# Transformer trunk: NSA, stick-breaking, convolution and MoBA mixers, each followed by MLP

A Trainium2 kernel in Tile, and a series of changes to it. Each change is traced through the code, then its result is given.

The kernel carries a residual `xr` of 256 tokens by 1024 features in SBUF through four mixers (`nsa`, `stick`, `conv`, `moba`), each followed by `mlp`. Weights arrive through `rawp`, are split into high and low parts in `hlp`, and TensorE accumulates three products per step in PSUM banks, in `nsa` those of tags "A" and "C"; there tag "B" serves transposes and scores. In `nsa`, `chunk(0)` to `chunk(5)` project queries, keys, values and gates, and `transpose_to` queues closures in `waiting`, which `proj` pops at the steps in `TURNS` and `flush()` empties. `compress` builds the compressed keys and values, and `attend` runs `scores` one unit ahead of `mix`, which writes `oT`. Dependencies between engines come from tracked tile accesses, and tiles of one tag take the pool's slots in the order of their first writes.

## The inputs

The reference program's inputs, by name, type and shape:

~~~text
x: float32 [1, 256, 1024]
attn_norm: float32 [4, 1024]
mlp_norm: float32 [4, 1024]
mlp_w_up: float32 [4, 1024, 4096]
mlp_w_down: float32 [4, 4096, 1024]
nsa_w_in: float32 [1, 1024, 2584]
nsa_q_norm: float32 [1, 128]
nsa_k_norm: float32 [1, 3, 128]
nsa_cmp_pos: float32 [1, 2, 32, 128]
nsa_w_cmp: float32 [1, 2, 32, 128, 128]
nsa_w_out: float32 [1, 1024, 1024]
sb_w_in: float32 [1, 1024, 3072]
sb_w_out: float32 [1, 1024, 1024]
conv_w_in: float32 [1, 1024, 2048]
conv_dw_w: float32 [1, 31, 1024]
conv_dw_b: float32 [1, 1024]
conv_ln_g: float32 [1, 1024]
conv_ln_b: float32 [1, 1024]
conv_w_out: float32 [1, 1024, 1024]
moba_w_in: float32 [1, 1024, 3072]
moba_q_norm: float32 [1, 128]
moba_k_norm: float32 [1, 128]
moba_w_out: float32 [1, 1024, 1024]
~~~

## The kernel

This version passes the check below. Parts that the changes do not touch are left out, as marked.

~~~python
import math
from contextlib import ExitStack
import numpy as np
import concourse.bass as bass
import concourse.tile as tile
from concourse import mybir
from concourse._compat import with_exitstack
F32 = mybir.dt.float32
F32R = mybir.dt.float32r
AF = mybir.ActivationFunctionType
ALU = mybir.AluOpType
AX = mybir.AxisListType
P = 128
S = 256
D = 1024
NT = S // P
KT = D // P
DFF = 4096
NH = 8
DH = 128
EPS = 1e-6
SCALE = DH ** -0.5
NEG = -1e30
CW = 31
NEG_SUM = -1e20
HU = 144
CONV_PLAN = (
# ... lines 28 to 30 left out
    (("stack", 3),),
    (("stack", 4), ("fetch", 0)),
    (("stack", 5), ("fetch", 1), ("pe", 0), ("taps", 4)),
    (("stack", 6), ("fetch", 2), ("pe", 1), ("taps", 5), ("pe", 2), ("taps", 6), ("split", 0)),
    (("stack", 7), ("fetch", 3), ("rows", 0), ("rows", 1), ("pe", 3), ("taps", 7), ("pe", 4), ("rows", 2), ("rows", 3),
     ("pe", 5), ("split", 1), ("pe", 6), ("rows", 4), ("rows", 5), ("pe", 7), ("rows", 6), ("rows", 7)),
)
FILL = 11
EARLY = 2
LATE = 8
STEPS = ((0, 1), (1, 1), (2, 2), (4, 2), (6, 2))
TURNS = (6,)
UNITS = ((4, 0), (4, 1)) + tuple((h, t) for t in range(2) for h in range(5, 8))
M1 = 3
LAG = 1
UPF = 2
FIRST = 4
NSA_CHUNKS = (
    [("kc", 0), ("kc", 1), ("vc", 0), ("vc", 1)],
    [("ks", 0), ("ks", 1), ("kw", 0), ("kw", 1)],
    [("q", 0), ("q", 1), ("q", 2), ("q", 3)],
    [("vs", 0), ("vw", 0), ("gates", 0)],
    [("vs", 1), ("vw", 1), ("q", 4)],
    [("q", 5), ("q", 6), ("q", 7)],
)
NSA_BASE = {"q": 0, "kc": 1024, "vc": 1280, "ks": 1536, "vs": 1792, "kw": 2048, "vw": 2304, "gates": 2560}
# ... lines 57 to 59 left out
def trunk(ctx: ExitStack, tc: tile.TileContext, A: dict, out: bass.AP):
    nc = tc.nc
    const = ctx.enter_context(tc.tile_pool(name="const", bufs=1))
    rawp = ctx.enter_context(tc.tile_pool(name="rawp", bufs=3))
    hlp = ctx.enter_context(tc.tile_pool(name="hlp", bufs=8))
    act = ctx.enter_context(tc.tile_pool(name="act", bufs=2))
    sm = ctx.enter_context(tc.tile_pool(name="sm", bufs=4))
    ps = ctx.enter_context(tc.tile_pool(name="ps", bufs=2, space=bass.MemoryType.PSUM))
    def bank(tag, name):
        return ps.tile([P, 512], F32, tag=tag, bufs=4 if tag == "B" else 2, name=name)
    def start_norm(i):
        n = Norm()
        n.g = gains[:, i]
        n.xT = act.tile([P, KT, 2, NT, P], F32R, tag="aT", name="xT")
        n.s2 = act.tile([P, S], F32, tag="s2", name="s2")
        return n
    def split(hi, lo, src):
        a = nc.scalar.copy(hi, src)
        return a, nc.vector.tensor_sub(lo, src, hi.bitcast(F32))
    def prep(n, m):
        gain_split(n, m)
        squares(n, m)
    def gain_split(n, m):
        hi = n.xT[:, m, 0].rearrange("p t c -> p (t c)")
        lo = n.xT[:, m, 1].rearrange("p t c -> p (t c)")
        nc.scalar.mul(hi, xr[:, m], n.g[:, m:m + 1])
        nc.vector.scalar_tensor_tensor(lo, xr[:, m], n.g[:, m:m + 1], hi.bitcast(F32), op0=ALU.mult, op1=ALU.subtract)
    def squares(n, m):
        if m == 0:
            nc.scalar.activation(n.s2, xr[:, m], AF.Square)
        else:
            sq = act.tile([P, S], F32, tag="sq", name="sq")
            nc.scalar.activation(sq, xr[:, m], AF.Square)
            nc.vector.tensor_add(n.s2, n.s2, sq)
    def token_stats(n, tag):
        o = bank(tag, "ms")
        for t in range(NT):
            nc.tensor.matmul(o[:, 2 * t:2 * t + 2], lhsT=n.s2[:, t * P:(t + 1) * P], rhs=mean[:, 0:2], start=t == 0,
                             stop=t == NT - 1, skip_group_check=True)
        n.me = sm.tile([P, NT], F32, tag="nme", name="nme")
        nc.vector.tensor_scalar(n.me, o[:, 0:2 * NT].rearrange("p (t c) -> p t c", c=2)[:, :, 0], EPS, None,
                                op0=ALU.add)
    def finish(m, o, n):
        nc.vector.tensor_add(xr[:, m], xr[:, m], o)
        prep(n, m)
    def rstd(n):
        r = sm.tile([P, NT], F32, tag="rstd", name="rstd")
        nc.gpsimd.tensor_tensor(r, n.me, nhalf[:, :NT], op=ALU.pow)
        return [r[:, t:t + 1] for t in range(NT)]
    def broadcast_rows(dst, cols, tag):
        o = bank(tag, "bc")
        for t in range(NT):
            nc.tensor.matmul(o[:, t * P:(t + 1) * P], lhsT=cols[t].to_broadcast([P, P]), rhs=ident, start=t == 0,
                             stop=t == NT - 1, skip_group_check=True)
        if dst is None:
            return o
        nc.scalar.copy(dst, o[:, :S])
    def piece(src, n, parts, before=None, raw=None):
        w = n // parts
        loaded = raw is not None
        if not loaded:
            raw = rawp.tile([P, 2048], F32, tag="raw", name="raw")
# ... lines 122 to 124 left out
        for i in range(parts):
            wh = hlp.tile([P, 1024], F32R, tag="wh", name="wh")
            wl = hlp.tile([P, 1024], F32R, tag="wl", name="wl")
# ... lines 128 to 140 left out
        return got
    def col_chunk(w, off, width, before=None, halves=(0, 1), raw=None):
        views = []
        for half in halves:
            n = 4 * width
            for wh, wl in piece(w[:, off + half * n:off + (half + 1) * n], n, 2, before, None if half else raw):
                for k in range(2):
                    views.append((wh[:, k * width:(k + 1) * width], wl[:, k * width:(k + 1) * width]))
        return views
    waiting = []
    def flush():
        while waiting:
            waiting.pop(0)()
    def mm3(o, aT, kt, t, w, first, last):
        wh, wl = w
        nc.tensor.matmul(o, lhsT=aT[:, kt, 0, t, :], rhs=wh, start=first, stop=False)
        nc.tensor.matmul(o, lhsT=aT[:, kt, 0, t, :], rhs=wl, start=False, stop=False)
        nc.tensor.matmul(o, lhsT=aT[:, kt, 1, t, :], rhs=wh, start=False, stop=last)
    def proj(aT, views, width, tags):
        os_ = [bank(tag, "proj") for tag in tags]
        for kt in range(KT):
            if kt in TURNS and waiting:
                waiting.pop(0)()
            for t in range(NT):
                mm3(os_[t][:, :width], aT, kt, t, views[kt], kt == 0, kt == KT - 1)
        return os_
# ... lines 167 to 175 left out
    def mm3_T(o, w, aT, kt, first, last):
        wh, wl = w
        nc.tensor.matmul(o, lhsT=wh, rhs=aT[:, kt, 0], start=first, stop=False, skip_group_check=True)
        nc.tensor.matmul(o, lhsT=wh, rhs=aT[:, kt, 1], start=False, stop=False, skip_group_check=True)
        nc.tensor.matmul(o, lhsT=wl, rhs=aT[:, kt, 0], start=False, stop=last, skip_group_check=True)
    class Acc:
        def __init__(self):
            self.b = {}
        def add(self, m, w, aT, kt, first, last):
            if m // 2 not in self.b:
                self.b[m // 2] = bank("AC"[m // 4], f"acc{m // 2}")
            fs = slice(m * P, (m + 1) * P)
            mm3_T(self.tile(m), (w[0][:, fs], w[1][:, fs]), aT, kt, first and m % 2 == 0, last)
        def tile(self, m):
            return self.b[m // 2][:, (m % 2) * S:(m % 2 + 1) * S]
    class Out:
        def __init__(self, aT, w, n, early=4):
            self.aT, self.n = aT, n
            self.w, self.src, self.raws = [], w, {}
            self.acc = Acc()
            if early:
                self.load(range(early))
        def load(self, parts):
            for i in parts:
                self.w += piece(self.src[:, i * 2048:(i + 1) * 2048], 2048, 2, raw=self.raws.get(i))
        def fetch(self, i, eng):
            self.raws[i] = rawp.tile([P, 2048], F32, tag="raw", name="raw")
            eng.dma_start(self.raws[i], self.src[:, i * 2048:(i + 1) * 2048])
        def go(self, kts, ms):
            last = KT - 1 in kts
            pairs = [(m, kt) for m in ms for kt in kts] if last else [(m, kt) for kt in kts for m in ms]
            for m, kt in pairs:
                self.acc.add(m, self.w[kt], self.aT, kt, kt == 0, kt == KT - 1)
                if kt == KT - 1:
                    finish(m, self.acc.tile(m), self.n)
    def mlp(i, n, nxt_i, side=None, raw=None):
        with tc.tile_pool(name=f"mlp{i}", bufs=2) as mp:
# ... lines 213 to 217 left out
            rinv = sm.tile([P, NT], F32, tag="rinv", name="rinv")
            if final:
                xs = [mp.tile([P, D], F32, tag=f"xs{t}", bufs=1, name=f"xs{t}") for t in range(NT)]
            def stats():
                token_stats(n, "B")
                nc.vector.reciprocal(rinv, n.me)
                if final:
                    for t in range(NT):
                        for c in range(2):
                            pt = bank("B", "xt")
                            for k in range(4):
                                nc.tensor.transpose(pt[:, k * P:(k + 1) * P], xr[:, 4 * c + k, t * P:(t + 1) * P],
                                                    ident)
                            nc.scalar.copy(xs[t][:, c * 512:(c + 1) * 512], pt)
            def add(t, h):
                y = mp.tile([P, 512], F32, tag="y", name="y")
                moved = nc.scalar.mul(y, rows[t, h], rinv[:, t:t + 1])
                def go():
                    pt = bank("A", "yT")
                    for k in range(4):
                        nc.tensor.transpose(pt[:, k * P:(k + 1) * P], y[:, k * P:(k + 1) * P], ident)
                    x = xr[:, 4 * h:4 * h + 4, t * P:(t + 1) * P]
                    nc.vector.tensor_add(x, x, pt.rearrange("p (a b) -> p a b", b=P))
                    if t == NT - 1:
                        for k in range(4):
                            gain_split(nxt, 4 * h + k)
                waiting.append(go)
                return moved
            def up(j):
                v = col_chunk(A[f"up{i}"], j * 4096, 512, raw=None if j else raw)
                s = mp.tile([P, 4, S], F32, tag="s", name="s")
                os_ = []
                for f in range(4):
# ... lines 251 to 253 left out
                    b = mp.tile([P, S], F32, tag="b", name="b")
                    nc.scalar.copy(b, o[:, S:])
                    nc.vector.tensor_add(s[:, f], o[:, :S], b)
                q = mp.tile([P, 4, S], F32, tag="q", name="q")
                nc.vector.scalar_tensor_tensor(q, s, 0.0, s, op0=ALU.max, op1=ALU.mult)
                u = mp.tile([P, 4, 2, NT, P], F32R, tag="u", name="u")
# ... lines 260 to 290 left out
            for j in range(9):
# ... lines 292 to 295 left out
                if j >= 1:
                    down(j - 1)
                    if side is not None:
                        side(j - 1)
            return nxt
    def gain_tables(eng, G, tabs, gains, gsw, n):
        st = rawp.tile([P, 2048], F32, tag="raw", name="tabs")
        g = st[:, :2 * n * DH].rearrange("p (i n d) -> p i n d", i=2, n=n)
        for i, a in enumerate((gains, gsw)):
            nc.sync.dma_start(g[:, i], bass.AP(tensor=a.tensor, offset=a.offset, ap=[[0, P], [DH, n], [1, DH]]))
        cs = st[:, 1024:].rearrange("p (t q i d) -> p t q i d", t=NT, q=2, i=2)
        nc.sync.dma_start(cs, tabs)
        for t in range(NT):
            for i in range(2):
                eng.tensor_tensor(G[:, t, i, 0], g[:, i, 0], cs[:, t, 0, i], op=ALU.mult)
                eng.tensor_tensor(G[:, t, i, 1:], g[:, i, 1:],
                                        cs[:, t, 1, i][:, None, :].to_broadcast([P, n - 1, DH]), op=ALU.mult)
    def swapped(a, nh):
        return bass.AP(tensor=a.tensor, offset=a.offset + 64, ap=[a.ap[0], [DH, nh], [-64, 2], [1, 64]])
    def head_sum(pool, v, nh, me, ss):
        sq = pool.tile([P, 4, DH], F32, tag="t2", bufs=3, name="sq")
        nc.scalar.activation(sq[:, :nh], v, AF.Square)
        nc.vector.tensor_reduce(ss, sq[:, :nh], axis=AX.X, op=ALU.add)
        nc.vector.tensor_scalar(ss, ss, me, None, op0=ALU.add)
    def head_scale(pool, v, nh, me, dst):
        ss = sm.tile([P, 4], F32, tag="ss", name="ss")
        head_sum(pool, v, nh, me, ss[:, :nh])
        nc.gpsimd.tensor_tensor(dst, ss[:, :nh], nhalf[:, :nh], op=ALU.pow)
    def head_scales(pool, os_, nh, he, joint=True):
        ss = sm.tile([P, NT, 4], F32, tag="ss2", name="ss2")
        got = []
        for t in range(NT):
            head_sum(pool, os_[t][:, :nh * DH].rearrange("p (h d) -> p h d", d=DH), nh, he[t], ss[:, t, :nh])
            if not joint:
                r = sm.tile([P, 4], F32, tag="rs", name="rs")
                nc.gpsimd.tensor_tensor(r[:, :nh], ss[:, t, :nh], nhalf[:, :nh], op=ALU.pow)
                got.append(r)
        if joint:
            rs = sm.tile([P, NT, 4], F32, tag="rs8", name="rs8")
            nc.gpsimd.tensor_tensor(rs[:, :, :nh], ss[:, :, :nh], nhalf[:, None, :nh].to_broadcast([P, NT, nh]),
                                    op=ALU.pow)
            got = [rs[:, t] for t in range(NT)]
        return got
    def rope(pool, src, nh, g1, g2, shape4=None):
        m1 = pool.tile([P, 4, DH], F32, tag="m1", bufs=M1, name="m1")
        m2 = pool.tile([P, 4, DH], F32, tag="t2", bufs=3, name="m2")
        v = src.rearrange("p (h d) -> p h d", d=DH)
        if shape4 is None:
            nc.vector.tensor_tensor(m1[:, :nh], v, g1, op=ALU.mult)
            nc.vector.tensor_tensor(m2[:, :nh].rearrange("p h (a b) -> p h a b", b=64), swapped(src, nh),
                                    g2.rearrange("p h (a b) -> p h a b", b=64), op=ALU.mult)
        else:
            for i in range(2):
                h2 = slice(2 * i, 2 * i + 2)
                nc.vector.tensor_tensor(m1[:, h2], v[:, h2], g1[i], op=ALU.mult)
                nc.vector.tensor_tensor(m2[:, h2].rearrange("p h (a b) -> p h a b", b=64),
                                        swapped(src[:, 2 * i * DH:], 2),
                                        g2[i].rearrange("p h (a b) -> p h a b", b=64), op=ALU.mult)
        nc.vector.tensor_add(m1[:, :nh], m1[:, :nh], m2[:, :nh])
        return m1
    def normed(pool, src, nh, rs):
        v = src.rearrange("p (h d) -> p h d", d=DH)
        qn = pool.tile([P, 4 * DH], F32, tag="t2", bufs=3, name="qn")
        nc.vector.tensor_tensor(qn[:, :nh * DH].rearrange("p (h d) -> p h d", d=DH), v,
                                rs[:, :nh, None].to_broadcast([P, nh, DH]), op=ALU.mult)
        return qn[:, :nh * DH]
    def head_eps(n):
        got = []
        for t in range(NT):
            e = sm.tile([P, 1], F32, tag="heps", name="heps")
            nc.vector.tensor_scalar(e, n.me[:, t:t + 1], DH * EPS, None, op0=ALU.mult)
            got.append(e)
        return got
    def nsa(n, first):
        aT = n.xT
        nxt = start_norm(4)
        with tc.tile_pool(name="nsa", bufs=1) as sp:
            G = sp.tile([P, NT, 2, 4, DH], F32, name="G")
            mks = sp.tile([P, 256], F32, name="mks")
            mk = sp.tile([P, 256], F32R, name="mk")
            diag2 = mk[:, None, :P].to_broadcast([P, 2, P])
            posT = sp.tile([P, 2, 32], F32, name="posT")
            qT = sp.tile([P, NH, S], F32, name="qT")
            kcat = sp.tile([P, 2, 544], F32, name="kcat")
            vv = sp.tile([P, NT, 2, 2, DH], F32, name="vv")
            gates = sp.tile([P, NT, NH, 3], F32, name="gates")
            rq = sp.tile([P, NT, NH], F32, name="rq")
            nrq = sp.tile([P, NT, NH], F32, name="nrq")
            vcmp = sp.tile([P, DH], F32, name="vcmp")
            wcmp = [sp.tile([P, P], F32, name=f"wcmp{i}") for i in range(3)]
            quarters = sp.tile([P, 32], F32, name="quarters")
            oT = act.tile([P, KT, 2, NT, P], F32R, tag="aT", name="oT")
            with tc.tile_pool(name="nsw", bufs=2) as wp:
                he, rx, nrx = [], [], []
                def stats():
                    token_stats(n, "B")
                    he.extend(head_eps(n))
                    rx.extend(rstd(n))
                    for t in range(NT):
                        r_ = sm.tile([P, 1], F32, tag="nrx", name="nrx")
                        nc.vector.tensor_scalar(r_, rx[t], -1.0, None, op0=ALU.mult)
                        nrx.append(r_)
                def transpose_to(dsts, srcs):
                    def go():
                        pt = bank("B", "pt")
                        for i, s_ in enumerate(srcs):
                            nc.tensor.transpose(pt[:, i * P:(i + 1) * P], s_, ident)
                        for d_, (a, b) in dsts:
                            v = pt[:, a * P:b * P].rearrange("p (a b) -> p a b", b=P)
                            if len(d_.shape) == 4:
                                v = v.rearrange("p a (n r) -> p a n r", r=16)
                            nc.scalar.copy(d_, v)
                    waiting.append(go)
                def queries(t, src, h0, nh):
                    v = src.rearrange("p (h d) -> p h d", d=DH)
                    head_scale(wp, v, nh, he[t], rq[:, t, h0:h0 + nh])
                    r = rope(wp, src, nh, G[:, t, 0, 0:1].to_broadcast([P, nh, DH]),
                             G[:, t, 1, 0:1].to_broadcast([P, nh, DH]))
                    nc.vector.tensor_scalar(nrq[:, t, h0:h0 + nh], rq[:, t, h0:h0 + nh], -1.0, None, op0=ALU.mult)
                    transpose_to([(qT[:, h0:h0 + nh, t * P:(t + 1) * P], (0, nh))], [r[:, h] for h in range(nh)])
                kcT = wp.tile([P, 2, 16, 36], F32, tag="kcT", bufs=1, name="kcT")
                ahead = []
                offs = [0]
                for heads in NSA_CHUNKS:
                    offs.append(offs[-1] + 8 * sum(24 if m == "gates" else DH for m, _ in heads))
                def chunk(ci):
                    width = (offs[ci + 1] - offs[ci]) // 8
                    if ci == 0:
                        views = col_chunk(A["nsa_w"], 0, width, first)
                        for m in range(KT):
                            squares(n, m)
                        ahead.extend(col_chunk(A["nsa_w"], offs[1], width, None, (0,)))
                        gain_tables(nc.vector, G, A["rope"], A["nsa_gain"], A["nsa_gsw"], 4)
                    elif ci == 1:
                        views = ahead + col_chunk(A["nsa_w"], offs[1], width, None, (1,))
                    else:
                        views = col_chunk(A["nsa_w"], offs[ci], width)
                    os_ = proj(aT, views, width, "AC")
                    for t in range(NT):
                        o = os_[t]
                        ts_ = slice(t * P, (t + 1) * P)
                        if not he:
                            stats()
                        if t == 0 and ci < 2:
                            rs = head_scales(wp, os_, 2 + 2 * ci, he)
                        if ci == 0:
                            kn = normed(wp, o[:, :256], 2, rs[t])
                            r = rope(wp, kn, 2, G[:, t, 0, 1:2].to_broadcast([P, 2, DH]),
                                     G[:, t, 1, 1:2].to_broadcast([P, 2, DH]))
                            vc = wp.tile([P, 2, DH], F32, tag="vc", name="vc")
                            nc.scalar.mul(vc, o[:, 256:].rearrange("p (a b) -> p a b", b=P), rx[t])
                            cols = [kcT[:, kv, :, 1 + 16 * t:17 + 16 * t].rearrange("p r (n g) -> p g n r", g=2)
                                    for kv in range(2)]
                            transpose_to([(cols[0], (0, 2)), (cols[1], (2, 4))],
                                         [r[:, 0], r[:, 1], vc[:, 0], vc[:, 1]])
                        elif ci == 1:
                            kn = normed(wp, o, 4, rs[t])
                            g1, g2 = ([G[:, t, i, 2 + k:3 + k].to_broadcast([P, 2, DH]) for k in range(2)]
                                      for i in range(2))
                            r = rope(wp, kn, 4, g1, g2, True)
                            base = 288 * t
                            transpose_to([(kcat[:, :, base:base + P], (0, 2)),
                                          (kcat[:, :, base + P:base + 2 * P], (2, 4))], [r[:, h] for h in range(4)])
                        elif ci == 2:
                            queries(t, o, 0, 4)
                        elif ci == 5:
                            queries(t, o[:, :384], 5, 3)
                        else:
                            g = ci - 3
                            nc.scalar.mul(vv[:, t, :, g], o[:, :256].rearrange("p (a b) -> p a b", b=P), rx[t])
                            if ci == 3:
                                gt = gates[:, t].rearrange("p a b -> p (a b)")
                                nc.scalar.activation(gt, o[:, 256:280], AF.Exp, scale=nrx[t])
                                nc.vector.tensor_scalar(gt, gt, 1.0, None, op0=ALU.add)
                            else:
                                queries(t, o[:, 256:384], 4, 1)
                def tables():
                    nc.sync.dma_start(mks, A["nsa_mask"])
                    nc.vector.tensor_copy(mk, mks)
                    nc.gpsimd.tensor_copy(identr, ident)
                    nc.sync.dma_start(posT, A["nsa_pos"])
                    nc.sync.dma_start(quarters, A["cmp_sum"])
                    nc.gpsimd.memset(kcT[:, :, :, 34:36], 0.0)
                    for z in [vcmp] + wcmp:
                        nc.gpsimd.memset(z, 0.0)
                    nc.gpsimd.tensor_copy(kcT[:, :, :, 0:34:33], posT.rearrange("p k (a r) -> p k r a", a=2))
                def compress(kv):
                    pc = bank("B", "pc")
                    for hf in range(2):
                        raw = rawp.tile([P, 2048], F32, tag="raw", name="rawc")
                        nc.sync.dma_start(raw, A["nsa_cmp"][:, kv, hf * 2048:(hf + 1) * 2048])
                        for k in range(16):
                            r, a = divmod(k, 2)
                            j = 64 * a + 32 * (r % 2)
                            nc.tensor.matmul(pc[j:j + 32, :DH], lhsT=kcT[:, kv, 8 * hf + r, 3 * a:3 * a + 32],
                                             rhs=raw[:, k * DH:(k + 1) * DH], start=hf == 0 and r < 2,
                                             stop=hf == 1 and r >= 6, skip_group_check=True)
                    if kv == 0:
                        flush()
                    part = wp.tile([P, DH], F32, tag="part", name="part")
                    nc.scalar.copy(part, pc[:, :DH])
                    pt = bank("B", "pt")
                    if kv == 0:
                        nc.tensor.matmul(pt[:, :32], lhsT=part, rhs=quarters, start=True, stop=True)
                        for g in range(2):
                            nc.scalar.copy(kcat[:, g, 256:288], pt[:, :32])
                    else:
                        nc.tensor.matmul(pt[:32, :DH], lhsT=quarters, rhs=part, start=True, stop=True)
                        nc.scalar.copy(vcmp[:32], pt[:32, :DH])
                def scores(h, t):
                    g = h // 4
                    w = (1 + t) * P
                    q = qT[:, h, t * P:(t + 1) * P]
                    r_, nr = rq[:, t, h:h + 1], nrq[:, t, h:h + 1]
                    mx = sm.tile([P, 3], F32, tag="mx", name="mx")
                    if t == 0:
                        s0 = bank("B", "sc")
                        nc.tensor.matmul(s0[:, 256:288], lhsT=identr, rhs=mk[:, P + 32 * g:][:, :32],
                                         start=True, stop=False, skip_group_check=True)
                        nc.tensor.matmul(s0[:, :256], lhsT=identr, rhs=diag2, start=False, stop=False,
                                         skip_group_check=True)
                        nc.tensor.matmul(s0[:, :288], lhsT=q, rhs=kcat[:, g, :288], start=False, stop=True,
                                         skip_group_check=True)
                        nc.vector.tensor_reduce(mx[:, 0:2], s0[:, :256].rearrange("p (a b) -> p a b", b=P),
                                                axis=AX.X, op=ALU.max)
                        views = [s0[:, :P], s0[:, P:256], s0[:, 256:288]]
                    else:
                        kb = kcat[:, g]
                        views = []
# ... lines 525 to 542 left out
                    nm = sm.tile([P, 3], F32, tag="nm", name="nm")
                    nc.vector.tensor_scalar(nm, mx, NEG_SUM, nr, op0=ALU.max, op1=ALU.mult)
                    pr = wp.tile([P, 544], F32, tag="pr", bufs=4, name="pr")
                    sums = sm.tile([P, 3], F32, tag="sums", name="sums")
# ... lines 547 to 549 left out
                    co = sm.tile([P, 3], F32, tag="co", name="co")
# ... lines 551 to 557 left out
                def mix(h, t, pr):
                    g = h // 4
                    nb = 1 + t
                    w = nb * P
                    pp = bank("C", "pp")
                    for i in range(2 * nb):
                        nc.tensor.transpose(pp[:, i * P:(i + 1) * P], pr[:, i * P:(i + 1) * P], ident)
                    PT = wp.tile([P, 4, P], F32, tag="PT", bufs=3, name="PT")
                    nc.scalar.copy(PT[:, :2 * nb], pp[:, :2 * w].rearrange("p (a b) -> p a b", b=P))
                    po = bank("C", "po")
                    nc.tensor.transpose(po[:32, :P], pr[:, 2 * w:2 * w + 32], ident)
                    PTc = wcmp[0]
                    wcmp.append(wcmp.pop(0))
                    nc.scalar.copy(PTc[:32], po[:32, :P])
                    ov = po[:, P:256]
                    for k in range(2 * nb):
                        nc.tensor.matmul(ov, lhsT=vv[:, k % nb, k // nb, g], rhs=PT[:, k], start=k == 0, stop=False)
                    nc.tensor.matmul(ov, lhsT=vcmp, rhs=PTc, start=False, stop=True)
                    split(oT[:, h, 0, t], oT[:, h, 1, t], ov)
                def attend(units, first=None):
                    held = []
                    for i, (h, t) in enumerate(units):
                        if first and i in first:
                            first[i]()
                        held.append((h, t, scores(h, t)))
                        if i >= LAG:
                            mix(*held.pop(0))
                    for u in held:
                        mix(*u)
                chunk(0)
                tables()
                chunk(1)
                chunk(2)
                chunk(3)
                compress(0)
                attend([(h, t) for t in range(NT) for h in range(4)], {1: lambda: compress(1)})
                chunk(4)
                chunk(5)
                attend(UNITS, {1: lambda: waiting.pop(0)(), 2: flush})
                o = Out(oT, A["nsa_wo"], nxt)
                o.go(range(4), range(4))
                o.go(range(4, 8), range(4))
                o.go(range(4), range(4, 8))
                o.go(range(4, 8), range(4, 8))
        return nxt
    def stick(n):
        aT = n.xT
        nxt = start_norm(5)
        with tc.tile_pool(name="sb", bufs=1) as sp, tc.tile_pool(name="sbw", bufs=2) as wp:
            mkr = sp.tile([P, P], F32R, name="mkr")
            tri = sp.tile([P, 2, P], F32R, name="tri")
            st = wp.tile([P, 384], F32, tag="e", bufs=3, name="st")
            nc.sync.dma_start(st, A["sb_tri"])
            nc.vector.tensor_copy(mkr, st[:, :P])
            nc.vector.tensor_copy(tri, st[:, P:].rearrange("p (a b) -> p a b", b=P))
            qT = sp.tile([P, NH, S], F32, name="qT")
            kT = sp.tile([P, NH, S], F32, name="kT")
            vv = sp.tile([P, NT, D], F32, name="vv")
            rbc = sp.tile([P, S], F32, name="rbc")
            rx = []
            def stats():
                token_stats(n, "C")
                rx.extend(rstd(n))
                broadcast_rows(rbc, rx, "C")
            oT = act.tile([P, KT, 2, NT, P], F32R, tag="aT", name="oT")
            def heads_T(col, dst, h0, scale):
# ... lines 624 to 626 left out
                for f in range(4):
# ... lines 628 to 632 left out
                    b = wp.tile([P, S], F32, tag="b", name="b")
                    nc.scalar.copy(b, o[:, S:])
                    nc.vector.tensor_add(b, o[:, :S], b)
                    nc.vector.scalar_tensor_tensor(dst[:, h0 + f], b, scale, rbc, op0=ALU.mult, op1=ALU.mult)
            def values(col, hf):
                v = col_chunk(A["sb_w"], col * 4096, 512)
                os_ = proj(aT, v, 512, "AC")
                for t in range(NT):
                    nc.scalar.mul(vv[:, t, hf * 512:(hf + 1) * 512], os_[t], rx[t])
            def logits(h):
# ... lines 643 to 649 left out
                e = wp.tile([P, 384], F32, tag="e", bufs=3, name="e")
# ... lines 651 to 653 left out
                s_ = wp.tile([P, 384], F32, tag="sp", bufs=2, name="sp_")
                nc.vector.scalar_tensor_tensor(s_, z, 0.0, e, op0=ALU.max, op1=ALU.add)
                parts = wp.tile([P, 2, 384], F32R, tag="parts", bufs=4, name="parts")
# ... lines 657 to 659 left out
            def weights(z, parts):
# ... lines 661 to 665 left out
                a = wp.tile([P, 384], F32, tag="a", bufs=4, name="a")
                nc.scalar.activation(a, z, AF.Exp)
                return a
            def mix(h, a):
                ov = bank("B", "ov")
                hs = slice(h * DH, (h + 1) * DH)
                nc.tensor.matmul(ov[:, :S], lhsT=vv[:, 0, hs], rhs=a[:, P:], start=True, stop=False)
                nc.tensor.matmul(ov[:, P:S], lhsT=vv[:, 1, hs], rhs=a[:, :P], start=False, stop=True)
                split(oT[:, h, 0], oT[:, h, 1], ov[:, :S].rearrange("p (t c) -> p t c", c=P))
# ... lines 675 to 692 left out
    def taps_tile(ch):
        w = tapp.tile([P, 8, 4, 32], F32, tag="taps", bufs=4, name="taps")
        nc.vector.tensor_tensor(w.rearrange("p g m (e q) -> p (g m e) q", q=16),
                                eye[:, None, :].to_broadcast([P, 64, 16]),
                                tp[:, ch, :, None].to_broadcast([P, 64, 16]), op=ALU.mult)
        taps[ch] = w
    def conv(n):
        aT = n.xT
        nxt = start_norm(6)
        with tc.tile_pool(name="cv", bufs=1) as sp, tc.tile_pool(name="cvw", bufs=2) as wp, \
                tc.tile_pool(name="cvd", bufs=2, space=bass.MemoryType.DRAM) as dp:
            cw = sp.tile([P, KT, 4], F32, name="cw")
            nc.sync.dma_start(cw, A["conv_small"])
            up = sp.tile([P, KT, 2, HU], F32, name="upad")
            nc.vector.memset(up[:, :, :, :15], 0.0)
            nc.vector.memset(up[:, :, :, 15 + P:], 0.0)
            us = sp.tile([P, KT, S], F32, name="us")
            st6 = sp.tile([P, KT, 6], F32, name="st6")
            mv = sp.tile([P, NT, 2], F32, name="mv")
            rbc = sp.tile([P, S], F32, name="rbc")
            oT = act.tile([P, KT, 2, NT, P], F32R, tag="aT", name="oT")
            ust, uc = {}, {}
            def stack(ch):
                dr = dp.tile([2, P, HU], F32, tag="dr", name="dr")
                last[:1] = [nc.scalar.dma_start(dr.rearrange("e p y -> p e y"), up[:, ch])]
                n = 8 * HU - 4
                st = wp.tile([P, 8 * HU], F32, tag="st", bufs=5, name="st")
# ... lines 720 to 724 left out
            def on_pe(ch):
# ... lines 726 to 733 left out
                uc[ch] = wp.tile([P, 2, P], F32, tag="uc", bufs=3, name="uc")
                last[2] = nc.vector.tensor_tensor(uc[ch], o[:, :S].rearrange("p (h j) -> p h j", h=2),
                                        cw[:, ch, 0:2, None].to_broadcast([P, 2, P]), op=ALU.add)
            def by_token(ch):
                u = uc.pop(ch)
                pt = bank("AC"[ch % 2], "uT")
                for h in range(2):
                    nc.tensor.transpose(pt[:, h * P:(h + 1) * P], u[:, h], ident)
                nc.vector.bn_stats(st6[:, ch], pt[:, :S].rearrange("p (g e q) -> p g q e", e=2, q=16))
                nc.scalar.copy(us[:, ch], pt[:, :S])
# ... lines 744 to 746 left out
            def split_out(i):
                with tc.issue_after(last[1].ins), tc.issue_after(last[2].ins):
                    outs[0].load([i])
            def fetch(i):
                k = 0 if i < 3 else 3
                with tc.issue_after(last[k].ins):
                    outs[0].fetch(i, nc.gpsimd if k else nc.scalar)
            def run(work):
                for kind, what in work:
                    {"stack": stack, "pe": on_pe, "rows": by_token, "fetch": fetch, "split": split_out,
                 "taps": taps_tile}[kind](what)
            def gate(ch, o):
                ab = wp.tile([P, 2, S], F32, tag="ab", name="ab")
                nc.vector.tensor_tensor(ab, o.rearrange("p (a b) -> p a b", a=2),
                                        rbc[:, None, :].to_broadcast([P, 2, S]), op=ALU.mult)
                last[1] = nc.scalar.activation(ab[:, 1], ab[:, 1], AF.Sigmoid)
                a, b = (ab[:, i].rearrange("p (j e) -> p e j", e=2) for i in range(2))
                last[2] = nc.vector.tensor_mul(up[:, ch, :, 15:15 + P], a, b)
                run(CONV_PLAN[ch])
# ... lines 766 to 796 left out
            rs = sm.tile([P, NT], F32, tag="rstd", name="rs")
# ... lines 798 to 802 left out
            for c0, w in STEPS:
                h = slice(c0, c0 + w)
                un = wp.tile([P, 2, NT, P], F32, tag="ab", name="un")
# ... lines 806 to 810 left out
                ac = wp.tile([P, 2, S], F32, tag="ac", name="ac")
# ... lines 812 to 824 left out
            raw = rawp.tile([P, 2048], F32, tag="raw", name="raw")
# ... lines 826 to 830 left out
    def moba(n):
        aT = n.xT
        nxt = start_norm(7)
        with tc.tile_pool(name="mb", bufs=1) as sp:
            G = sp.tile([P, NT, 2, 2, DH], F32, name="G")
            qT = sp.tile([P, NH, S], F32, name="qT")
            kT = sp.tile([P, NH, S], F32, name="kT")
            vv = sp.tile([P, NT, D], F32, name="vv")
            mkr = sp.tile([P, P], F32R, name="mkr")
            rq = sp.tile([P, NT, NH], F32, name="rq")
            oT = act.tile([P, KT, 2, NT, P], F32R, tag="aT", name="oT")
            with tc.tile_pool(name="mbw", bufs=2) as wp:
                st = wp.tile([P, 384], F32, tag="p2", bufs=4, name="st")
                he, rx = [], []
                def stats():
                    token_stats(n, "B")
                    he.extend(head_eps(n))
                    rx.extend(rstd(n))
                def heads(col, dst, h0, ty):
# ... lines 850 to 855 left out
                    for t in range(NT):
# ... lines 857 to 868 left out
                        def go(r=r, t=t):
                            pt = bank("B", "pt")
                            for h in range(4):
                                nc.tensor.transpose(pt[:, h * P:(h + 1) * P], r[:, h], ident)
                            nc.scalar.copy(dst[:, h0:h0 + 4, t * P:(t + 1) * P], pt.rearrange("p (a b) -> p a b", b=P))
                        waiting.append(go)
                def values(col, hf):
                    v = col_chunk(A["moba_w"], col * 4096, 512)
                    os_ = proj(aT, v, 512, "AC")
                    for t in range(NT):
                        nc.scalar.mul(vv[:, t, hf * 512:(hf + 1) * 512], os_[t], rx[t])
                def weights(h):
# ... lines 881 to 887 left out
                    nm = sm.tile([P, 2], F32, tag="nm", name="nm")
# ... lines 889 to 892 left out
                    p = wp.tile([P, 384], F32, tag="p2", bufs=4, name="p")
                    sums = sm.tile([P, 2], F32, tag="sums", name="sums")
# ... lines 895 to 901 left out
                def turned(p):
                    pp = bank("B", "pp")
                    for i, c in enumerate((S, 0, P)):
                        nc.tensor.transpose(pp[:, i * P:(i + 1) * P], p[:, c:c + P], ident)
                    pT = wp.tile([P, 384], F32, tag="pT", bufs=4, name="pT")
                    nc.scalar.copy(pT, pp[:, :384])
                    return pT
                def mix(h, pT):
                    ov = bank("B", "ov")
                    hs = slice(h * DH, (h + 1) * DH)
                    nc.tensor.matmul(ov[:, :S], lhsT=vv[:, 0, hs], rhs=pT[:, :S], start=True, stop=False)
                    nc.tensor.matmul(ov[:, P:S], lhsT=vv[:, 1, hs], rhs=pT[:, S:], start=False, stop=True)
                    split(oT[:, h, 0], oT[:, h, 1], ov[:, :S].rearrange("p (t c) -> p t c", c=P))
                heads(0, kT, 0, 1)
                heads(1, qT, 0, 0)
                values(2, 0)
                flush()
                p = [weights(h) for h in range(4)]
                heads(3, kT, 4, 1)
                pT = [turned(x) for x in p]
                heads(4, qT, 4, 0)
                for h in range(4):
                    mix(h, pT[h])
                flush()
                p = [weights(h) for h in range(4, 8)]
                values(5, 1)
                o = Out(oT, A["moba_wo"], nxt)
                pT = []
                for kt in range(4):
                    o.go([kt], range(8))
                    pT.append(turned(p[kt]))
                for h in range(4):
                    mix(4 + h, pT[h])
                o.go(range(4, 8), range(8))
        return nxt
    xr = const.tile([P, KT, S], F32, name="xr")
    gains = const.tile([P, 8, KT], F32, name="gains")
    ident = const.tile([P, P], F32, name="ident")
    nc.scalar.dma_start(gains, A["norms"])
    nc.scalar.dma_start(ident, A["ident"])
    nhalf = const.tile([P, 4], F32, name="nhalf")
    nc.vector.memset(nhalf, -0.5)
    mean = const.tile([P, P], F32, name="mean")
    nc.vector.memset(mean, 1.0 / D)
    n = start_norm(0)
    feats = list(range(KT))
    def load_x():
        m = feats.pop(0)
        if m < 2 or m % 2 == 0:
            ms = slice(m, m + (1 if m < 2 else 2))
            nc.sync.dma_start(xr[:, ms], A["x"][:, ms])
        return lambda: gain_split(n, m)
    o = bank("C", "warm")
    for _ in range(10):
        nc.tensor.matmul(o[:, :P], lhsT=mean, rhs=mean, start=True, stop=True)
    identr = const.tile([P, P], F32R, name="identr")
    n = nsa(n, load_x)
    n = mlp(0, n, 1)
    n = stick(n)
    taps = {}
    with tc.tile_pool(name="taps", bufs=1) as tapp:
        tp = tapp.tile([P, KT, 64], F32, name="tp")
        nc.sync.dma_start(tp, A["conv_taps"])
        eye = tapp.tile([P, 16], F32, name="eye")
        nc.sync.dma_start(eye, A["eye16"])
        n = mlp(1, n, 2, lambda j: taps_tile(j) if j < 4 else None)
        n, raw = conv(n)
    n = mlp(2, n, 3, None, raw)
    n = moba(n)
    mlp(3, n, None)
def _chunks(w, cols):
    out = []
    for c in cols:
        a = np.concatenate([w[:, i:j] for i, j in c], axis=1)
        out.append(a.reshape(KT, P, -1).transpose(1, 0, 2).reshape(P, -1))
    return np.ascontiguousarray(np.concatenate(out, axis=1))
def _even(n, width=512):
    return [[(i, i + width)] for i in range(0, n, width)]
# ... lines 980 to 1011 left out
def _layout(x):
# ... lines 1013 to 1052 left out
    a["eye16"] = np.tile(np.repeat(np.eye(16, dtype=np.float32), 4, axis=0), (2, 1))
# ... lines 1054 to 1057 left out
def kernel(**inputs):
# ... lines 1059 to 1062 left out
    aps = {k[3:]: nc.dram_tensor(k, v.shape, mybir.dt.from_np(v.dtype), kind="ExternalInput").ap()
           for k, v in arrays.items()}
    out = nc.dram_tensor("out", (S, D), F32, kind="ExternalOutput").ap()
# ... lines 1066 to 1072 left out
~~~

## The check

Each version is built for the chip and then run in the instruction-level simulator with its race detector on. The run must end, and the outputs must be finite and agree with the reference within bounds. A version can fail by a data race (a PSUM bank conflict among them), a semaphore race, a deadlock, NaN or inf, wrong values, a read of memory that it has not written, or a refusal by the build. The simulator fills memory that was never written with NaN and refuses most reads of bytes that still belong to an earlier tile. Tile gives a tile its slot at its first write; tiles of one tag take their slots in the order in which the code first writes them, while other ready work may be reordered; a deadlock over slots is found when the kernel is built.

## Change 1, to the kernel above

~~~diff
--- before.py
+++ after.py
@@ -39,7 +39,7 @@
 EARLY = 2
 LATE = 8
 STEPS = ((0, 1), (1, 1), (2, 2), (4, 2), (6, 2))
-TURNS = (6,)
+TURNS = (3, 6)
 UNITS = ((4, 0), (4, 1)) + tuple((h, t) for t in range(2) for h in range(5, 8))
 M1 = 3
 LAG = 1
@@ -479,19 +479,21 @@
                     for z in [vcmp] + wcmp:
                         nc.gpsimd.memset(z, 0.0)
                     nc.gpsimd.tensor_copy(kcT[:, :, :, 0:34:33], posT.rearrange("p k (a r) -> p k r a", a=2))
+                held = nxt.xT.rearrange("p k s t c -> p (k s t c)").bitcast(F32)
+                def fetch(kv):
+                    for hf in range(2):
+                        h = slice(hf * 2048, (hf + 1) * 2048)
+                        nc.sync.dma_start(held[:, h], A["nsa_cmp"][:, kv, h])
                 def compress(kv):
                     pc = bank("B", "pc")
                     for hf in range(2):
-                        raw = rawp.tile([P, 2048], F32, tag="raw", name="rawc")
-                        nc.sync.dma_start(raw, A["nsa_cmp"][:, kv, hf * 2048:(hf + 1) * 2048])
                         for k in range(16):
                             r, a = divmod(k, 2)
                             j = 64 * a + 32 * (r % 2)
                             nc.tensor.matmul(pc[j:j + 32, :DH], lhsT=kcT[:, kv, 8 * hf + r, 3 * a:3 * a + 32],
-                                             rhs=raw[:, k * DH:(k + 1) * DH], start=hf == 0 and r < 2,
-                                             stop=hf == 1 and r >= 6, skip_group_check=True)
-                    if kv == 0:
-                        flush()
+                                             rhs=held[:, (16 * hf + k) * DH:(16 * hf + k + 1) * DH],
+                                             start=hf == 0 and r < 2, stop=hf == 1 and r >= 6,
+                                             skip_group_check=True)
                     part = wp.tile([P, DH], F32, tag="part", name="part")
                     nc.scalar.copy(part, pc[:, :DH])
                     pt = bank("B", "pt")
@@ -587,9 +589,12 @@
                 chunk(0)
                 tables()
                 chunk(1)
+                fetch(0)
                 chunk(2)
+                compress(0)
+                fetch(1)
                 chunk(3)
-                compress(0)
+                flush()
                 attend([(h, t) for t in range(NT) for h in range(4)], {1: lambda: compress(1)})
                 chunk(4)
                 chunk(5)
~~~

The change loads the `nsa_cmp` taps by `fetch` into `nxt.xT` instead of `rawp` tiles, moves `compress(0)` before `chunk(3)`, takes `flush()` out of `compress`, and lets `proj` pop `waiting` at two steps. Two things are to be checked: whether `oT` can get an "aT" slot when `nxt.xT` is first written by `fetch(0)`, and whether both `kcT` transposes are issued before `compress(0)` reads `kcT`.

Pool `act` has `bufs=2`, and `n.xT`, `nxt.xT` and `oT` all carry tag "aT". A tile takes its slot at its first write. `gain_split` writes `n.xT`; `fetch(0)` then writes `held`, a view of `nxt.xT`, so both slots are taken before the first `attend`. `nxt.xT` is written again by `finish`, which needs `oT`. Only `n.xT` could make room, and `chunk(4)` and `chunk(5)` still read it.

In `mix`, `split(oT[:, h, 0, t], oT[:, h, 1, t], ov)` reads `po`, tag "C", two slots. The `po` tiles of the first two units stay held, and the third `pp` finds no slot. `proj` in `chunk(4)` puts t=1 in tag "C", behind the `pp` and `po` of all eight units. So `oT` waits for `n.xT`, `n.xT` for `chunk(4)`, `chunk(4)` for "C", and "C" for `oT`.

`chunk(0)` queues two `kcT` closures and `chunk(1)` pops them at steps 3 and 6, ahead of `compress(0)`; that place holds. The circle is a deadlock over slots.

Verdict: it deadlocks.

Result: the version deadlocked.

~~~text
DeadlockException: Deadlock detected!
Tile wh_1498 (needed by I-1500, InstTensorCopy from kernel.py::130) is waiting for a slot of tag 'wh' (without tag= or offset=, a tile's tag is its name) of pool 'hlp' (bufs=8); all of that tag's slots are held by wh_1000, wh_1004, wh_1010, wh_1014, wh_1096, wh_1100, wh_1106, wh_1110.
Tile oT_117 (needed by I-755, InstTensorCopy from kernel.py::77) is waiting for a slot of tag 'aT' of pool 'act' (bufs=2); all of that tag's slots are held by xT_83, xT_97.
Tile pp_808 (needed by I-809, InstMatmult from kernel.py::566) is waiting for a slot of tag 'C' of pool 'ps' (bufs=2); all of that tag's slots are held by po_749, po_781.
[cut]
~~~

## Change 2, to the kernel above

This one passes the check and is taken as given; a later change starts from it.

~~~diff
--- before.py
+++ after.py
@@ -479,6 +479,11 @@
                     for z in [vcmp] + wcmp:
                         nc.gpsimd.memset(z, 0.0)
                     nc.gpsimd.tensor_copy(kcT[:, :, :, 0:34:33], posT.rearrange("p k (a r) -> p k r a", a=2))
+                held = nxt.xT.rearrange("p k s t c -> p (k s t c)").bitcast(F32)
+                def fetch(kv):
+                    for hf in range(2):
+                        h = slice(hf * 2048, (hf + 1) * 2048)
+                        nc.sync.dma_start(held[:, h], A["nsa_cmp"][:, kv, h])
                 def compress(kv):
                     pc = bank("B", "pc")
                     for hf in range(2):
@@ -934,14 +939,16 @@
                     mix(4 + h, pT[h])
                 o.go(range(4, 8), range(8))
         return nxt
+    const.tile([P, 96], F32, name="front")
     xr = const.tile([P, KT, S], F32, name="xr")
+    ident = const.tile([P, P], F32, name="ident")
+    identr = const.tile([P, P], F32R, name="identr")
+    mean = const.tile([P, P], F32, name="mean")
     gains = const.tile([P, 8, KT], F32, name="gains")
-    ident = const.tile([P, P], F32, name="ident")
     nc.scalar.dma_start(gains, A["norms"])
     nc.scalar.dma_start(ident, A["ident"])
-    nhalf = const.tile([P, 4], F32, name="nhalf")
+    nhalf = const.tile([P, 64], F32, name="nhalf")
     nc.vector.memset(nhalf, -0.5)
-    mean = const.tile([P, P], F32, name="mean")
     nc.vector.memset(mean, 1.0 / D)
     n = start_norm(0)
     feats = list(range(KT))
@@ -954,7 +961,6 @@
     o = bank("C", "warm")
     for _ in range(10):
         nc.tensor.matmul(o[:, :P], lhsT=mean, rhs=mean, start=True, stop=True)
-    identr = const.tile([P, P], F32R, name="identr")
     n = nsa(n, load_x)
     n = mlp(0, n, 1)
     n = stick(n)
@@ -962,7 +968,7 @@
     with tc.tile_pool(name="taps", bufs=1) as tapp:
         tp = tapp.tile([P, KT, 64], F32, name="tp")
         nc.sync.dma_start(tp, A["conv_taps"])
-        eye = tapp.tile([P, 16], F32, name="eye")
+        eye = tapp.tile([P, P], F32, name="eye")[:, :16]
         nc.sync.dma_start(eye, A["eye16"])
         n = mlp(1, n, 2, lambda j: taps_tile(j) if j < 4 else None)
         n, raw = conv(n)
~~~

## Change 3, to the kernel above

~~~diff
--- before.py
+++ after.py
@@ -321,6 +321,7 @@
         ss = sm.tile([P, 4], F32, tag="ss", name="ss")
         head_sum(pool, v, nh, me, ss[:, :nh])
         nc.gpsimd.tensor_tensor(dst, ss[:, :nh], nhalf[:, :nh], op=ALU.pow)
+    power = [None]
     def head_scales(pool, os_, nh, he, joint=True):
         ss = sm.tile([P, NT, 4], F32, tag="ss2", name="ss2")
         got = []
@@ -332,8 +333,8 @@
                 got.append(r)
         if joint:
             rs = sm.tile([P, NT, 4], F32, tag="rs8", name="rs8")
-            nc.gpsimd.tensor_tensor(rs[:, :, :nh], ss[:, :, :nh], nhalf[:, None, :nh].to_broadcast([P, NT, nh]),
-                                    op=ALU.pow)
+            power[:] = [nc.gpsimd.tensor_tensor(rs[:, :, :nh], ss[:, :, :nh],
+                                                nhalf[:, None, :nh].to_broadcast([P, NT, nh]), op=ALU.pow)]
             got = [rs[:, t] for t in range(NT)]
         return got
     def rope(pool, src, nh, g1, g2, shape4=None):
@@ -418,6 +419,11 @@
                 offs = [0]
                 for heads in NSA_CHUNKS:
                     offs.append(offs[-1] + 8 * sum(24 if m == "gates" else DH for m, _ in heads))
+                early = [wp.tile([P, 2048], F32, tag="taps", bufs=1, name="taps"), qT.rearrange("p h s -> p (h s)")]
+                def taps(kv, hf, raw=None):
+                    raw = rawp.tile([P, 2048], F32, tag="raw", name="rawc") if raw is None else raw
+                    (nc.sync if kv else nc.gpsimd).dma_start(raw, A["nsa_cmp"][:, kv, hf * 2048:(hf + 1) * 2048])
+                    return raw
                 def chunk(ci):
                     width = (offs[ci + 1] - offs[ci]) // 8
                     if ci == 0:
@@ -438,6 +444,10 @@
                             stats()
                         if t == 0 and ci < 2:
                             rs = head_scales(wp, os_, 2 + 2 * ci, he)
+                            if ci == 1:
+                                with tc.issue_after(power[0].ins):
+                                    for hf in range(2):
+                                        taps(0, hf, early[hf])
                         if ci == 0:
                             kn = normed(wp, o[:, :256], 2, rs[t])
                             r = rope(wp, kn, 2, G[:, t, 0, 1:2].to_broadcast([P, 2, DH]),
@@ -464,9 +474,10 @@
                             g = ci - 3
                             nc.scalar.mul(vv[:, t, :, g], o[:, :256].rearrange("p (a b) -> p a b", b=P), rx[t])
                             if ci == 3:
-                                gt = gates[:, t].rearrange("p a b -> p (a b)")
+                                gt = wp.tile([P, 24], F32, tag="gt", name="gt")
                                 nc.scalar.activation(gt, o[:, 256:280], AF.Exp, scale=nrx[t])
                                 nc.vector.tensor_scalar(gt, gt, 1.0, None, op0=ALU.add)
+                                nc.vector.reciprocal(gates[:, t].rearrange("p a b -> p (a b)"), gt)
                             else:
                                 queries(t, o[:, 256:384], 4, 1)
                 def tables():
@@ -476,8 +487,6 @@
                     nc.sync.dma_start(posT, A["nsa_pos"])
                     nc.sync.dma_start(quarters, A["cmp_sum"])
                     nc.gpsimd.memset(kcT[:, :, :, 34:36], 0.0)
-                    for z in [vcmp] + wcmp:
-                        nc.gpsimd.memset(z, 0.0)
                     nc.gpsimd.tensor_copy(kcT[:, :, :, 0:34:33], posT.rearrange("p k (a r) -> p k r a", a=2))
                 def compress(kv):
                     pc = bank("B", "pc")
@@ -588,8 +597,9 @@
                 tables()
                 chunk(1)
                 chunk(2)
+                compress(0)
                 chunk(3)
-                compress(0)
+                flush()
                 attend([(h, t) for t in range(NT) for h in range(4)], {1: lambda: compress(1)})
                 chunk(4)
                 chunk(5)
~~~

The change adds early `nsa_cmp` loads into a `taps` tile and `qT`, stores a reciprocal in `gates`, drops the memsets of `vcmp` and `wcmp`, and moves `compress(0)` before `chunk(3)`. Two things are to be checked: whether the code that reads `gates` expects the reciprocal form, and whether every partition of `vcmp` and `PTc` that the last matmul in `mix` reads has been written.

`chunk(3)` used to leave `1 + exp(-x)` in `gates`, at least 1; it now writes the reciprocal, at most 1. The diff edits only this writer and no line that uses `gates`, so code that was right for the old form receives a different number. That is a fault of values, which shows only when the outputs of a completed run are compared with the reference.

`vcmp` is [128, 128], and its one remaining writer is `nc.scalar.copy(vcmp[:32], pt[:32, :DH])` in `compress(1)`. `PTc` likewise gets only `PTc[:32]`. The dropped loop `for z in [vcmp] + wcmp:` was what wrote partitions 32 to 127 of all four tiles. In `attend`, `compress(1)` runs at unit 1, then `mix` for unit 0 issues `nc.tensor.matmul(ov, lhsT=vcmp, rhs=PTc, start=False, stop=True)`, which contracts over all 128 partitions.

Of the rows of `vcmp` it reads, 96 were never written, and the simulator refuses that read in the first `mix`, long before any output is compared. On a chip, stale bytes would enter the sum.

Verdict: it reads memory that it has not written, or goes out of bounds.

Result: the version read memory that it had not written, or went out of bounds.

~~~text
RuntimeError: Attempt to read data for sbuf tensor vcmp_112 (id: 26) accessed memory that's partially uninitialized
~~~

## Change 4, on top of change 2

~~~diff
--- before.py
+++ after.py
@@ -39,7 +39,7 @@
 EARLY = 2
 LATE = 8
 STEPS = ((0, 1), (1, 1), (2, 2), (4, 2), (6, 2))
-TURNS = (6,)
+TURNS = (3, 6)
 UNITS = ((4, 0), (4, 1)) + tuple((h, t) for t in range(2) for h in range(5, 8))
 M1 = 3
 LAG = 1
@@ -64,7 +64,9 @@
     hlp = ctx.enter_context(tc.tile_pool(name="hlp", bufs=8))
     act = ctx.enter_context(tc.tile_pool(name="act", bufs=2))
     sm = ctx.enter_context(tc.tile_pool(name="sm", bufs=4))
+    edge = ctx.enter_context(tc.tile_pool(name="edge", bufs=1))
     ps = ctx.enter_context(tc.tile_pool(name="ps", bufs=2, space=bass.MemoryType.PSUM))
+    edge.tile([P, 96], F32, name="back")
     def bank(tag, name):
         return ps.tile([P, 512], F32, tag=tag, bufs=4 if tag == "B" else 2, name=name)
     def start_norm(i):
@@ -479,11 +481,6 @@
                     for z in [vcmp] + wcmp:
                         nc.gpsimd.memset(z, 0.0)
                     nc.gpsimd.tensor_copy(kcT[:, :, :, 0:34:33], posT.rearrange("p k (a r) -> p k r a", a=2))
-                held = nxt.xT.rearrange("p k s t c -> p (k s t c)").bitcast(F32)
-                def fetch(kv):
-                    for hf in range(2):
-                        h = slice(hf * 2048, (hf + 1) * 2048)
-                        nc.sync.dma_start(held[:, h], A["nsa_cmp"][:, kv, h])
                 def compress(kv):
                     pc = bank("B", "pc")
                     for hf in range(2):
~~~

The change makes `proj` pop `waiting` at steps 3 and 6, adds an `edge` pool whose `back` tile nothing writes, and removes the uncalled `fetch` with its `held` view. Two things are to be checked: whether `waiting` still holds an entry when `attend(UNITS, ...)` calls `waiting.pop(0)()`, and whether the build accepts the unwritten `back` tile with all pools still fitting in SBUF.

`compress(0)` follows `chunk(3)` and its `flush()` leaves `waiting` empty. No closure is queued in the first `attend`. `chunk(4)` then appends two closures through `queries`, for head 4 at t=0 and t=1. The `proj` of `chunk(5)` pops these at steps 3 and 6, after which its own two `queries` calls append heads 5 to 7. So `waiting` holds two entries at `attend(UNITS, ...)`. Head 4 is already in `qT` for units 0 and 1, `waiting.pop(0)()` takes the first entry at unit 1, and `flush` issues the second at unit 2, ahead of `scores` for head 5.

`back` is named by no instruction: nothing reads it, and nothing waits for it. Counted in full it is 384 bytes per partition. The tiles printed for `conv` come to 53,072 bytes, `taps` to 18,944, `const` 10,624, `rawp` 24,576, `hlp` 65,536, `act` 36,864 and `sm` under 2,048. With `edge` the sum is under 212,048, inside the roughly 208 KiB (212,992 bytes) which the Trainium skill's SBUF page calls usable. The removed `held` and `fetch` issued nothing.

Verdict: it passes the check.

Result: the version passed the check.

## Change 5, to the kernel above

~~~diff
--- before.py
+++ after.py
@@ -490,8 +490,6 @@
                             nc.tensor.matmul(pc[j:j + 32, :DH], lhsT=kcT[:, kv, 8 * hf + r, 3 * a:3 * a + 32],
                                              rhs=raw[:, k * DH:(k + 1) * DH], start=hf == 0 and r < 2,
                                              stop=hf == 1 and r >= 6, skip_group_check=True)
-                    if kv == 0:
-                        flush()
                     part = wp.tile([P, DH], F32, tag="part", name="part")
                     nc.scalar.copy(part, pc[:, :DH])
                     pt = bank("B", "pt")
@@ -588,8 +586,9 @@
                 tables()
                 chunk(1)
                 chunk(2)
+                compress(0)
                 chunk(3)
-                compress(0)
+                flush()
                 attend([(h, t) for t in range(NT) for h in range(4)], {1: lambda: compress(1)})
                 chunk(4)
                 chunk(5)
~~~

The change calls `compress(0)` before `chunk(3)` instead of after it, and moves the `flush()` from inside `compress` to just after `chunk(3)`. Two things are to be checked: whether both of the `kcT` transposes queued by `chunk(0)` have been issued before `compress(0)` reads `kcT`, and whether every queued write of `kcat` and `qT` is issued before `attend` reads them.

`chunk(0)` ends with two closures in `waiting`, one `kcT` transpose per t. With `TURNS = (6,)`, the `proj` of `chunk(1)` pops the first and the `proj` of `chunk(2)` the second. These write columns 1 to 16 and 17 to 32 of `kcT`; `tables()` writes columns 0 and 33 from `posT` and zeroes 34 and 35. `compress(0)` reads `3 * a:3 * a + 32`, columns 0 to 34, and stands after `chunk(2)`. All its sources are issued ahead of it, and the tracked accesses make the matmuls wait for them.

After `chunk(2)`, `waiting` holds four entries: `kcat` for t=0 and t=1, then `qT` heads 0 to 3 for t=0 and t=1. `chunk(3)` pops one and appends none, and `flush()` issues the other three ahead of `attend`. The transposes fill `kcat` columns 0 to 255 and 288 to 543, and `compress(0)` fills 256 to 287, so the 544 columns are complete and no two writers overlap. `scores` finds both operands written.

Verdict: it passes the check.

Result: the version passed the check.

## Change 6, on top of change 5

~~~diff
--- before.py
+++ after.py
@@ -321,6 +321,7 @@
         ss = sm.tile([P, 4], F32, tag="ss", name="ss")
         head_sum(pool, v, nh, me, ss[:, :nh])
         nc.gpsimd.tensor_tensor(dst, ss[:, :nh], nhalf[:, :nh], op=ALU.pow)
+    power = [None]
     def head_scales(pool, os_, nh, he, joint=True):
         ss = sm.tile([P, NT, 4], F32, tag="ss2", name="ss2")
         got = []
@@ -332,8 +333,8 @@
                 got.append(r)
         if joint:
             rs = sm.tile([P, NT, 4], F32, tag="rs8", name="rs8")
-            nc.gpsimd.tensor_tensor(rs[:, :, :nh], ss[:, :, :nh], nhalf[:, None, :nh].to_broadcast([P, NT, nh]),
-                                    op=ALU.pow)
+            power[:] = [nc.gpsimd.tensor_tensor(rs[:, :, :nh], ss[:, :, :nh],
+                                                nhalf[:, None, :nh].to_broadcast([P, NT, nh]), op=ALU.pow)]
             got = [rs[:, t] for t in range(NT)]
         return got
     def rope(pool, src, nh, g1, g2, shape4=None):
@@ -418,6 +419,11 @@
                 offs = [0]
                 for heads in NSA_CHUNKS:
                     offs.append(offs[-1] + 8 * sum(24 if m == "gates" else DH for m, _ in heads))
+                early = [wp.tile([P, 2048], F32, tag="taps", bufs=1, name="taps"), qT.rearrange("p h s -> p (h s)")]
+                def taps(kv, hf, raw=None):
+                    raw = rawp.tile([P, 2048], F32, tag="raw", name="rawc") if raw is None else raw
+                    (nc.sync if kv else nc.gpsimd).dma_start(raw, A["nsa_cmp"][:, kv, hf * 2048:(hf + 1) * 2048])
+                    return raw
                 def chunk(ci):
                     width = (offs[ci + 1] - offs[ci]) // 8
                     if ci == 0:
@@ -438,6 +444,10 @@
                             stats()
                         if t == 0 and ci < 2:
                             rs = head_scales(wp, os_, 2 + 2 * ci, he)
+                            if ci == 1:
+                                with tc.issue_after(power[0].ins):
+                                    for hf in range(2):
+                                        taps(0, hf, early[hf])
                         if ci == 0:
                             kn = normed(wp, o[:, :256], 2, rs[t])
                             r = rope(wp, kn, 2, G[:, t, 0, 1:2].to_broadcast([P, 2, DH]),
@@ -482,8 +492,7 @@
                 def compress(kv):
                     pc = bank("B", "pc")
                     for hf in range(2):
-                        raw = rawp.tile([P, 2048], F32, tag="raw", name="rawc")
-                        nc.sync.dma_start(raw, A["nsa_cmp"][:, kv, hf * 2048:(hf + 1) * 2048])
+                        raw = taps(kv, hf) if kv else early[hf]
                         for k in range(16):
                             r, a = divmod(k, 2)
                             j = 64 * a + 32 * (r % 2)
~~~

The change loads the taps of `compress(0)` during `chunk(1)` from the GpSimd queue, into a new `taps` tile and into `qT`, and leaves the `rawp` loads to `compress(1)`. Two things are to be checked: whether `compress(0)` reads the taps in `qT` before any transpose from `queries` overwrites them, and whether the `nsw` pool with the added `taps` tile still fits in SBUF.

`early[1]` is `qT` seen as [128, 2048], and `early[0]` the new `taps` tile; `chunk(1)` loads both from the GpSimd queue at t=0. `compress(0)` stands after `chunk(2)` and reads them as `raw`. The closures that write `qT` are appended by `queries` in `chunk(2)`, after its `proj`, behind two `kcat` closures. `chunk(3)` pops one `kcat` entry, and `flush()` after `chunk(3)` issues the other and then the two for `qT`. The order on `qT` is therefore load, matmul reads, transposed queries, and the tracked accesses enforce both edges, the first through the DMA's completion. No query lands on taps still needed.

`taps` adds 8,192 bytes per partition. The printed tiles of `nsw` came to 34,816 and now to 43,008; those of `nsa` are 29,632, `const` 10,000, `rawp` 24,576, `hlp` 65,536, `act` 36,864 and `sm` under 2,048. The sum is under 211,664 bytes, below the roughly 208 KiB (212,992) given as usable on the Trainium skill's SBUF page. `compress(1)` takes its two `rawp` tiles through `nc.sync`.

Verdict: it passes the check.

Result: the version passed the check.

## Change 7, on top of change 4

~~~diff
--- before.py
+++ after.py
@@ -39,7 +39,7 @@
 EARLY = 2
 LATE = 8
 STEPS = ((0, 1), (1, 1), (2, 2), (4, 2), (6, 2))
-TURNS = (3, 6)
+TURNS = (6,)
 UNITS = ((4, 0), (4, 1)) + tuple((h, t) for t in range(2) for h in range(5, 8))
 M1 = 3
 LAG = 1
@@ -64,9 +64,7 @@
     hlp = ctx.enter_context(tc.tile_pool(name="hlp", bufs=8))
     act = ctx.enter_context(tc.tile_pool(name="act", bufs=2))
     sm = ctx.enter_context(tc.tile_pool(name="sm", bufs=4))
-    edge = ctx.enter_context(tc.tile_pool(name="edge", bufs=1))
     ps = ctx.enter_context(tc.tile_pool(name="ps", bufs=2, space=bass.MemoryType.PSUM))
-    edge.tile([P, 96], F32, name="back")
     def bank(tag, name):
         return ps.tile([P, 512], F32, tag=tag, bufs=4 if tag == "B" else 2, name=name)
     def start_norm(i):
~~~

The change sets `TURNS` back to one pop of `waiting` per `proj` call and removes the `edge` pool with its unwritten `back` tile. Two things are to be checked: whether both `kcT` transposes from `chunk(0)` are still issued before `compress(0)` reads `kcT`, and whether the `rope` results held by closures in `waiting` can share the three "m1" slots without blocking later work.

`chunk(0)` queues two `kcT` closures. With `TURNS = (6,)` each `proj` call pops at most one: `chunk(1)` issues t=0 and `chunk(2)` issues t=1. `compress(0)` is called after `chunk(3)`, so both transposes are in the instruction stream before its matmuls read `kcT`. `back` was named by no instruction, so losing `edge` removes no access.

`rope` writes "m1" six times up to `chunk(2)`, two per chunk, with `M1 = 3` slots. The fourth needs the first tile's slot, whose closure is popped in `chunk(1)`; the fifth needs the second's, popped in `chunk(2)`. The sixth needs the third's, whose closure is popped at step 6 of `chunk(3)`, later in the code.

That wait ends. The matmuls of `chunk(3)` read `n.xT` and weights and use the second "A" and "C" slots, while `chunk(2)` holds at most one of each; the popped transposes read the third tile and write tag "B". None needs the sixth tile, and ready work may pass the waiting rope. In `chunk(5)` three closures remain, which three slots hold. Nothing is blocked.

Verdict: it passes the check.

Result: the version passed the check.

## Change 8, on top of change 5

~~~diff
--- before.py
+++ after.py
@@ -39,7 +39,7 @@
 EARLY = 2
 LATE = 8
 STEPS = ((0, 1), (1, 1), (2, 2), (4, 2), (6, 2))
-TURNS = (6,)
+TURNS = (3, 6)
 UNITS = ((4, 0), (4, 1)) + tuple((h, t) for t in range(2) for h in range(5, 8))
 M1 = 3
 LAG = 1
@@ -479,17 +479,21 @@
                     for z in [vcmp] + wcmp:
                         nc.gpsimd.memset(z, 0.0)
                     nc.gpsimd.tensor_copy(kcT[:, :, :, 0:34:33], posT.rearrange("p k (a r) -> p k r a", a=2))
+                held = nxt.xT.rearrange("p k s t c -> p (k s t c)").bitcast(F32)
+                def fetch(kv):
+                    for hf in range(2):
+                        h = slice(hf * 2048, (hf + 1) * 2048)
+                        nc.sync.dma_start(held[:, h], A["nsa_cmp"][:, kv, h])
                 def compress(kv):
                     pc = bank("B", "pc")
                     for hf in range(2):
-                        raw = rawp.tile([P, 2048], F32, tag="raw", name="rawc")
-                        nc.sync.dma_start(raw, A["nsa_cmp"][:, kv, hf * 2048:(hf + 1) * 2048])
                         for k in range(16):
                             r, a = divmod(k, 2)
                             j = 64 * a + 32 * (r % 2)
                             nc.tensor.matmul(pc[j:j + 32, :DH], lhsT=kcT[:, kv, 8 * hf + r, 3 * a:3 * a + 32],
-                                             rhs=raw[:, k * DH:(k + 1) * DH], start=hf == 0 and r < 2,
-                                             stop=hf == 1 and r >= 6, skip_group_check=True)
+                                             rhs=held[:, (16 * hf + k) * DH:(16 * hf + k + 1) * DH],
+                                             start=hf == 0 and r < 2, stop=hf == 1 and r >= 6,
+                                             skip_group_check=True)
                     part = wp.tile([P, DH], F32, tag="part", name="part")
                     nc.scalar.copy(part, pc[:, :DH])
                     pt = bank("B", "pt")
@@ -585,11 +589,14 @@
                 chunk(0)
                 tables()
                 chunk(1)
+                fetch(0)
+                compress(0)
                 chunk(2)
-                compress(0)
+                fetch(1)
+                compress(1)
                 chunk(3)
                 flush()
-                attend([(h, t) for t in range(NT) for h in range(4)], {1: lambda: compress(1)})
+                attend([(h, t) for t in range(NT) for h in range(4)])
                 chunk(4)
                 chunk(5)
                 attend(UNITS, {1: lambda: waiting.pop(0)(), 2: flush})
~~~

The change loads the `nsa_cmp` taps by `fetch` into `nxt.xT`, runs `compress(0)` after `chunk(1)` and `compress(1)` after `chunk(2)`, and lets `proj` pop `waiting` at steps 3 and 6. Two things are to be checked: whether both `kcT` transposes are issued within `chunk(1)`, and whether `oT` can be written in the first `attend` with `n.xT` and `nxt.xT` both holding "aT" slots.

`chunk(0)` appends two `kcT` closures, and `TURNS = (3, 6)` lets the `proj` of `chunk(1)` pop one at step 3 and one at step 6. `tables()` has already written columns 0 and 33 to 35. `compress(0)` after `chunk(1)` therefore reads a complete `kcT`, and this place holds.

`n.xT`, `nxt.xT` and `oT` share tag "aT", which has two slots. `gain_split` gives `n.xT` one, and `fetch(0)`, by writing `held`, gives `nxt.xT` the other. `finish` still has to write `nxt.xT` after `oT` has been read, so that slot stays taken. `n.xT` stays too, for the `proj` calls of `chunk(4)` and `chunk(5)`.

In the first `attend`, `po` of unit 0 waits in `split` for `oT`, and so does `po` of unit 1. They fill the two slots of tag "C", and `pp` of the third unit stops. `chunk(4)` needs a "C" bank for t=1, and its turn comes after the tiles of all eight units. `oT` waits for `n.xT`, `n.xT` for `chunk(4)`, `chunk(4)` for `po`, and `po` for `oT`. The build deadlocks.

Verdict: it deadlocks.

Result: the version deadlocked.

~~~text
DeadlockException: Deadlock detected!
Tile oT_117 (needed by I-755, InstTensorCopy from kernel.py::77) is waiting for a slot of tag 'aT' of pool 'act' (bufs=2); all of that tag's slots are held by xT_83, xT_97.
Tile pp_808 (needed by I-809, InstMatmult from kernel.py::566) is waiting for a slot of tag 'C' of pool 'ps' (bufs=2); all of that tag's slots are held by po_749, po_781.
Tile wh_1498 (needed by I-1500, InstTensorCopy from kernel.py::130) is waiting for a slot of tag 'wh' (without tag= or offset=, a tile's tag is its name) of pool 'hlp' (bufs=8); all of that tag's slots are held by wh_1000, wh_1004, wh_1010, wh_1014, wh_1096, wh_1100, wh_1106, wh_1110.
[cut]
~~~
